# A change to a kernel

A Trainium2 kernel in Tile. Each change is traced through the code before it is run; then its result is given, and at the end why.

## The inputs

From the reference program:

~~~python
D_MODEL = 1024
BATCH = 1
SEQ = 1024
DEPTH = 1
GRID_W = 64
CTX_LEN = 256
LRU_WIDTH = 1024
LRU_HEADS = 8
LRU_HEAD_DIM = LRU_WIDTH // LRU_HEADS
LRU_C = 8.0
CONV_WIDTH = 4
CONV_PAD_LEFT = 2
CONV_PAD_RIGHT = CONV_WIDTH - 1 - CONV_PAD_LEFT
FOURIER_WIDTH = 512
FOURIER_GROUPS = 4
FOURIER_GROUP_DIM = FOURIER_WIDTH // FOURIER_GROUPS
N_BRANCHES = 2
IN_COLS = 2 * LRU_WIDTH + FOURIER_WIDTH + N_BRANCHES * D_MODEL
D_FF = 4 * D_MODEL
N_MOD = 6
EPS = 1e-6
POS_MAX_PERIOD = 10000.0
kernel_name = "hybrid_rglru_fnet_dit_block"
_drawn_inputs = setup_inputs
def setup_inputs(seed: int = 0) -> dict:
    key = jax.random.key(seed)
    ks = jax.random.split(key, 24)
    f32 = jnp.float32
    nrm = lambda k, shape, fan_in: jax.random.normal(k, shape, f32) * (fan_in ** -0.5)
    u = jax.random.uniform(ks[12], (DEPTH, 2, LRU_WIDTH), f32, minval=0.9, maxval=0.999)
    s = u ** (1.0 / LRU_C)
    lam = jnp.log(s) - jnp.log1p(-s)
    return {
        "x": jax.random.normal(ks[0], (BATCH, SEQ, D_MODEL), f32),
        "c": jax.random.normal(ks[1], (BATCH, D_MODEL), f32),
        "ctx": jax.random.normal(ks[2], (BATCH, CTX_LEN, D_MODEL), f32),
        "c_ctx": jax.random.normal(ks[3], (D_MODEL,), f32),
        "w_mod": nrm(ks[4], (DEPTH, D_MODEL, N_MOD * D_MODEL), D_MODEL),
        "b_mod": 0.01 * jax.random.normal(ks[5], (DEPTH, N_MOD * D_MODEL), f32),
        "g_mix": 1.0 + 0.05 * jax.random.normal(ks[6], (DEPTH, D_MODEL), f32),
        "w_in": nrm(ks[7], (DEPTH, D_MODEL, IN_COLS), D_MODEL),
        "conv_w": nrm(ks[8], (DEPTH, CONV_WIDTH, LRU_WIDTH), CONV_WIDTH),
        "conv_b": 0.01 * jax.random.normal(ks[9], (DEPTH, LRU_WIDTH), f32),
        "w_a": nrm(ks[10], (DEPTH, 2, LRU_HEADS, LRU_HEAD_DIM, LRU_HEAD_DIM), LRU_HEAD_DIM),
        "b_a": 0.01 * jax.random.normal(ks[11], (DEPTH, 2, LRU_WIDTH), f32),
        "w_x": nrm(ks[13], (DEPTH, 2, LRU_HEADS, LRU_HEAD_DIM, LRU_HEAD_DIM), LRU_HEAD_DIM),
        "b_x": 0.01 * jax.random.normal(ks[14], (DEPTH, 2, LRU_WIDTH), f32),
        "lam": lam,
        "w_lru_out": nrm(ks[15], (DEPTH, LRU_WIDTH, D_MODEL), LRU_WIDTH),
        "w_f_out": nrm(ks[16], (DEPTH, FOURIER_WIDTH, D_MODEL), FOURIER_WIDTH),
        "w_out": nrm(ks[17], (DEPTH, D_MODEL, D_MODEL), D_MODEL),
        "g_mlp": 1.0 + 0.05 * jax.random.normal(ks[18], (DEPTH, D_MODEL), f32),
        "w1": nrm(ks[19], (DEPTH, D_MODEL, D_FF), D_MODEL),
        "w2": nrm(ks[20], (DEPTH, D_FF, D_MODEL), D_FF),
        "g_final": 1.0 + 0.05 * jax.random.normal(ks[21], (D_MODEL,), f32),
    }
def setup_inputs(seed=0):
    import zlib
    import numpy as np
    out = dict(_drawn_inputs(seed))
    spreads = {}
    factors = {'conv_b': 4.135, 'b_a': 55.934, 'b_x': 22.208}
    for name, (base, spread) in spreads.items():
        noise = np.random.default_rng([zlib.crc32(name.encode()), seed]).standard_normal(out[name].shape)
        drawn = base * np.exp(spread * noise) if base else spread * noise
        out[name] = __import__('jax').numpy.asarray(drawn.astype(out[name].dtype))
    for name, factor in factors.items():
        out[name] = (out[name] * factor).astype(out[name].dtype)
    return out
~~~

## The kernel

This version passes the check below. Parts that the changes do not touch are left out, as marked.

~~~python
import math
from contextlib import ExitStack, contextmanager
import numpy as np
import concourse.bass as bass
import concourse.tile as tile
from concourse import mybir
from concourse._compat import with_exitstack
from concourse.masks import make_identity
F32 = mybir.dt.float32
F32R = mybir.dt.float32r
BF16 = mybir.dt.bfloat16
I32 = mybir.dt.int32
AF = mybir.ActivationFunctionType
ALU = mybir.AluOpType
P = 128
D = 1024
T = 1024
TC = 256
TL = T + TC
KT = 8
FF = 4096
HB = 512
NK = 258
PAGE = 1032
EPS = 1e-6
PRIO = 600
GC0 = math.sqrt(2.0 / math.pi)
GC1 = GC0 * 0.044715
V_C, V_CC, V_GMIX, V_GMLP, V_CW, V_CB, V_BA, V_BX, V_LAM = 0, 8, 16, 24, 32, 64, 72, 88, 104
V_SH1, V_SC1, V_SH2, V_SC2 = 120, 128, 136, 144
NV = 152
WIN_UY, WIN_UF, WIN_GA, WIN_GB = 8, 16, 20, 28
def f32(ap):
    return ap.bitcast(F32)
@with_exitstack
def block_kernel(es: ExitStack, tc: tile.TileContext, a, out):
    nc = tc.nc
    V, S, PE, G = nc.vector, nc.scalar, nc.tensor, nc.gpsimd
    dma = nc.sync.dma_start
    const = es.enter_context(tc.tile_pool(name="const", bufs=1))
    wp = es.enter_context(tc.tile_pool(name="wp", bufs=4))
    sm = es.enter_context(tc.tile_pool(name="sm", bufs=4))
    pg = es.enter_context(tc.tile_pool(name="pg", bufs=24))
    pools = {}
    def psum_pool(name, bufs):
        if "open" in pools:
            pools["open"].__exit__(None, None, None)
        pools["open"] = tc.tile_pool(name=name, bufs=bufs, space=bass.MemoryType.PSUM, reuse_waits="tile")
        pools["psum"] = pools["open"].__enter__()
    psum_pool("psum", 3)
    es.callback(lambda: pools["open"].__exit__(None, None, None))
    dram = es.enter_context(tc.tile_pool(name="dram", bufs=1, space=bass.MemoryType.DRAM))
    uid = [0]
    def nm(s):
        uid[0] += 1
        return f"{s}_{uid[0]}"
    def page(shape, dt=F32, pool=None, tag="s"):
        return (pool or pg).tile(shape, dt, tag=tag, name=nm("pg"))
    def mm_ps():
        return pools["psum"].tile([P, 1024], F32, tag="mm", name=nm("mm"))
    def sm_ps():
        return pools["psum"].tile([P, HB], F32, tag="sm", name=nm("smp"), bufs=2)
    def bank():
        return pools["psum"].tile([P, HB], F32, tag="bk", name=nm("bk"))
    def wr_tile():
        return wp.tile([P, 1024], F32, tag="wr", name=nm("wr"))
    def tiny(w, dt=F32):
        return sm.tile([P, 32], dt, tag="tiny", name=nm("tiny"), bufs=12)[:, 0:w]
    def split(src, hi, lo):
        return S.activation(hi, src, AF.Copy), V.tensor_tensor(lo, src, f32(hi), ALU.subtract)
    @contextmanager
    def after(*ops):
        with ExitStack() as st:
            for o in ops:
                st.enter_context(tc.issue_after(o.ins))
            yield
    class Stream:
        def __init__(self, items):
            self.items, self.raw, self.done, self.i = items, [], [], 0
        def take(self, prio=PRIO):
            if prio is not None:
                with tc.high_priority(offset=prio):
                    self.ahead()
            w = self.done[self.i]
            self.done[self.i] = None
            self.i += 1
            return w
        def ahead(self, split_to=None, load_to=None):
# ... lines 89 to 93 left out
            while len(self.done) < min(self.i + 3 if split_to is None else split_to, len(self.items)):
                j = len(self.done)
                r, shape = self.raw[j], self.items[j][1]
                h, l = (wp.tile([P, 1024], F32R, tag=t, name=nm(t), bufs=n)[:, 0:shape[1] * shape[2]]
# ... lines 98 to 104 left out
    order = [(a["win"][WIN_UF + g], W8) for g in range(4)]
# ... lines 106 to 114 left out
    def passes(w, x):
        return ((w[0], x[0]), (w[0], x[1]), (w[1], x[0]))
    ident = const.tile([P, P], F32, name="ident")
    make_identity(nc, ident)
    ones = const.tile([P, 1], F32, name="ones")
    V.memset(ones, 1.0)
    eps = const.tile([P, 1], F32, name="eps")
    V.memset(eps, EPS)
    pv = const.tile([P, NV], F32, name="pv")
    half = const.tile([P, 48], F32, name="half")
    def col(i, t=pv):
        return t[:, i:i + 1]
# ... lines 127 to 143 left out
    silu = const.tile([P, 16], F32, name="silu")
    gb = const.tile([P, 16], F32, name="gb")
    lneg = const.tile([P, 16], F32, name="lneg")
    lhalf = const.tile([P, 16], F32, name="lhalf")
    def prep_lam():
        lam = pv[:, V_LAM:V_LAM + 16]
        ab, z, d, s2, acc = tiny(16), tiny(16), tiny(16), tiny(16), tiny(16)
        V.scalar_tensor_tensor(ab, lam, -1.0, lam, ALU.mult, ALU.max)
        S.activation(z, ab, AF.Exp, scale=-1.0)
# ... lines 153 to 165 left out
    def rstd(ss):
        r = tiny(ss.shape[1])
        S.activation(r, ss, AF.Sqrt, scale=1.0 / D, bias=eps)
        V.reciprocal(r, r)
        return r
    def square_sum(src, dst):
        j = sm.tile([P, 1024], BF16, tag="jk", name=nm("jk"), bufs=2)
        S.activation(j[:, 0:src.shape[1]], src, AF.Square, accum_out=dst)
    ga_d = dram.tile([KT, P, T], F32, name="ga_d")
    z_d = dram.tile([KT, P, T], F32, name="z_d")
    gt_d = dram.tile([2, D], F32, name="gt_d")
    gyb_d = dram.tile([KT, P, T], F32, name="gyb_d")
    x2_d = dram.tile([KT, P, D], F32, name="x2_d")
    act_d = dram.tile([FF // P, P, T], F32, name="act_d")
    mod = const.tile([P, 64], F32, name="mod")
    M_SH1, M_GS1, M_SHC, M_GSC, M_SH2, M_GS2 = 0, 8, 16, 24, 32, 40
    gacc, nacc = const.tile([P, D], F32, name="gacc"), [0]
    def gemv_load(kp, new):
        wm = [new([P, 2, 4 * P]) for _ in range(4)]
        for i in range(4):
            dma(wm[i], a["wm0"][kp, :, 2 * i:2 * i + 2, :])
        return wm
    def gemv_acc(wm, which, acc=None, ks=range(KT)):
        if acc is None:
            acc = gacc[:, 4 * P * (nacc[0] % 2):4 * P * (nacc[0] % 2 + 1)]
            nacc[0] += 1
        for k in ks:
            sc = col(8 * which + k, silu)
            w = wm[k // 2][:, k % 2, :]
            if k == 0:
                V.tensor_scalar(acc, w, sc, None, ALU.mult)
            else:
                V.scalar_tensor_tensor(acc, w, sc, acc, ALU.mult, ALU.add)
        return acc
    def gemv_cols(kp, which, acc, ps=None):
        ps = sm_ps() if ps is None else ps
        for j in range(4):
            PE.matmul(ps[:, j:j + 1], acc[:, P * j:P * (j + 1)], ones, start=True, stop=True)
        b, kt = (M_SH1, M_SHC)[which] + 2 * kp, 2 * kp
        d = mod[:, b + 8:b + 10]
        V.tensor_tensor(mod[:, b:b + 2], ps[:, 0:4:2], pv[:, V_SH1 + kt:V_SH1 + kt + 2], ALU.add)
        V.tensor_tensor(d, ps[:, 1:4:2], pv[:, V_GMIX + kt:V_GMIX + kt + 2], ALU.mult)
        V.tensor_tensor(d, d, gb[:, kt:kt + 2], ALU.add)
    class Gemvs:
        def __init__(self):
            self.order, self.k, self.acc = [1, 2, 0, 3], 0, gacc
        def steps(self, n, last=None):
            if self.k == KT:
                self.reduce()
            with after(*([last] if last else [])):
                for k in range(self.k, self.k + n):
                    w = wr_tile()
                    dma(w, a["wm1"][k, :, self.order[0] * D:(self.order[0] + 1) * D])
                    if k == 0:
                        V.tensor_scalar(self.acc, w, col(k, silu), None, ALU.mult)
                    else:
                        V.scalar_tensor_tensor(self.acc, w, col(k, silu), self.acc, ALU.mult, ALU.add)
                    self.k = k + 1
        def reduce(self):
            c0 = self.order.pop(0)
            self.k = 0
            if c0 in (0, 3):
                self.rows(c0 // 3)
            else:
                self.cols(c0)
        def rows(self, i):
            br = wr_tile()
            dma(br[0:1], a["brow"][i:i + 1])
            for h in range(2):
                s = slice(h * HB, (h + 1) * HB)
                ps = sm_ps()
                PE.matmul(ps[0:1], ones, self.acc[:, s], start=True, stop=True)
                V.tensor_tensor(br[0:1, s], br[0:1, s], ps[0:1], ALU.add)
            dma(gt_d[i:i + 1], br[0:1])
        def cols(self, c0):
            ps = sm_ps()
            for k in range(KT):
                PE.matmul(ps[:, k:k + 1], self.acc[:, k * P:(k + 1) * P], ones, start=True, stop=True)
            if c0 == 1:
                V.tensor_tensor(mod[:, M_SH2:M_SH2 + 8], ps[:, 0:8], pv[:, V_SH2:V_SH2 + 8], ALU.add)
            else:
                d = mod[:, M_GS2:M_GS2 + 8]
                V.tensor_tensor(d, ps[:, 0:8], pv[:, V_GMLP:V_GMLP + 8], ALU.mult)
                V.tensor_tensor(d, d, gb[:, 8:16], ALU.add)
# ... lines 250 to 252 left out
    a64 = const.tile([P, 2, 2, NK], F32R, tag="gt", name="a64")
    def lat_mm(ps, w, k):
        for i, (l, r) in enumerate(passes(w, hT[k])):
            for h in range(2):
                PE.matmul(ps[:, h * HB:(h + 1) * HB], l[:, k, :], r[:, h * HB:(h + 1) * HB],
                          start=k == 0 and i == 0, stop=k == KT - 1 and i == 2)
    def mm_lat(prio=PRIO):
        w = weights.take(prio)
        ps = mm_ps()
        for k in range(KT):
            lat_mm(ps, w, k)
        return ps
    with tc.tile_pool(name="xp", bufs=16, reuse_waits="tile") as xp:
        def xpage(shape, dt=F32):
            return page(shape, dt, xp, "x")
# ... lines 268 to 291 left out
        def add_pos(i):
            V.tensor_tensor(xs[i][:, 0:HB], xs[i][:, 0:HB], pos[i], ALU.add)
            V.tensor_tensor(xs[i][:, HB:D], xs[i][:, HB:D], ec2, ALU.add)
            square_sum(xs[i], ss[:, i:i + 1])
            rs.append(tiny(1))
            S.activation(rs[i], ss[:, i:i + 1], AF.Sqrt, scale=1.0 / D, bias=eps)
        def normalise(i):
            V.reciprocal(rs[i], rs[i])
            if i % 2 == 0 or i == KT - 1:
                S.activation(xs[i], xs[i], AF.Copy, scale=rs[i])
            else:
                V.tensor_scalar(xs[i], xs[i], rs[i], None, ALU.mult)
        def transposed(kt):
            pss = [sm_ps() for _ in range(2)]
            for h in range(2):
                for i in range(4):
                    PE.transpose(pss[h][:, i * P:(i + 1) * P], xs[4 * h + i][:, kt * P:(kt + 1) * P], ident)
            return pss
        def modulate(kt, pss, between=None):
            hf = xpage([P, T])
            for h in range(2):
                s = slice(h * HB, (h + 1) * HB)
                S.activation(hf[:, s], pss[h], AF.Identity, scale=col(M_GS1 + kt, mod), bias=col(M_SH1 + kt, mod))
                if between:
                    split(hf[:, s], *(t[:, s] for t in hT[kt]))
                    between(h)
            if not between:
                split(hf, *hT[kt])
# ... lines 320 to 343 left out
            def uf_mm(kt, gs=range(3)):
                for g in gs:
                    lat_mm(psf[g], wuf[g], kt)
# ... lines 347 to 366 left out
        def merge_gate(m, new=xpage):
            ps = mm_lat()
            g = new([P, T])
            S.activation(g, ps, AF.Tanh, scale=0.5)
            dma(ga_d[m], g)
        dcs = sm.tile([P, 130], F32, tag="dcs", name="dcs", bufs=1)
        dma(dcs, a["dcs"])
        dch = sm.tile([P, 130], F32R, tag="dch", name="dch", bufs=1)
        dcl = sm.tile([P, 130], F32R, tag="dcl", name="dcl", bufs=1)
        split(dcs, dch, dcl)
        tab = []
        def load_tab(i):
            r = page([P, 2, 2, NK], F32, xp, "x")
            dma(r, a["tab"][i])
            h, l = page([P, 2, 2, NK], F32R, xp, "x"), page([P, 2, 2, NK], F32R, xp, "x")
            split(r, h, l)
            tab.append((h, l, r))
        e256 = sm.tile([P, 2, 2], F32, tag="e256", name="e256", bufs=1)
        pq = [[page([P, 4, 256], F32R, xp, "x") for _ in range(2)] for _ in range(2)]
        p64 = sm.tile([P, 4, 4], F32, tag="p64", name="p64", bufs=1)
        def fourier_in(psu):
            u = xpage([P, T])
            S.activation(u, psu, AF.Copy)
            return u
# ... lines 391 to 421 left out
        def load_ctx():
            sc_ = tiny(2)
            for i in range(2):
                xt = xpage([P, D])
                dma(xt, a["ctx"][i * P:(i + 1) * P])
                square_sum(xt, sc_[:, i:i + 1])
                xcn.append(xt)
            r = rstd(sc_)
            for i in range(2):
                S.activation(xcn[i], xcn[i], AF.Copy, scale=r[:, i:i + 1])
        def ctx_in(kt):
            ps = sm_ps()
            for i in range(2):
                PE.transpose(ps[:, i * P:(i + 1) * P], xcn[i][:, kt * P:(kt + 1) * P], ident)
            hf = sm.tile([P, TC], F32, tag="jk", name=nm("hfc"), bufs=2)
            S.activation(hf, ps[:, 0:TC], AF.Identity, scale=col(M_GSC + kt, mod), bias=col(M_SHC + kt, mod))
            split(hf, hC[kt // 4][0][:, kt % 4, :], hC[kt // 4][1][:, kt % 4, :])
# ... lines 439 to 462 left out
        es256 = sm.tile([P, 3], F32, tag="es256", name="es256", bufs=1)
        V.tensor_copy(es256[:, 0:2], pse[:, 0:2])
        V.tensor_copy(es256[0:4, 2:3], pse[0:4, 2:3])
        ps = mm_ps()
# ... lines 467 to 495 left out
    with tc.tile_pool(name="lp", bufs=14, reuse_waits="tile") as lp:
        def lt(dt=F32, n=TL):
            return lp.tile([P, n], dt, tag="l" if n == TL else "t", name=nm("l"), bufs=12 if n == TL else 2)
        def conv(hd):
            w = weights.take()
            ps, pc = mm_ps(), sm_ps()
            for k in range(KT):
                lat_mm(ps, w, k)
                for i, (l, r) in enumerate(passes(w, hC[k // 4])):
                    PE.matmul(pc[:, 0:TC], l[:, k, :], r[:, k % 4, :],
                              start=k == 0 and i == 0, stop=k == KT - 1 and i == 2)
            with tc.high_priority(offset=150):
                return conv_out(hd, ps, pc)
        def conv_out(hd, ps, pc):
            xc = lt()
            for src, o0, n in ((ps, 0, T), (pc, T, TC)):
                dst = xc[:, o0:o0 + n]
                S.activation(dst, src[:, 0:n], AF.Identity, scale=col(V_CW + 16 + hd), bias=col(V_CB + hd))
                for k, d0, d1, s0 in ((0, 2, n, 0), (1, 1, n, 0), (3, 0, n - 1, 1)):
                    V.scalar_tensor_tensor(dst[:, d0:d1], src[:, s0:s0 + d1 - d0], col(V_CW + 8 * k + hd),
                                           dst[:, d0:d1], ALU.mult, ALU.add)
            xh, xl = lt(F32R), lt(F32R)
            split(xc, xh, xl)
            return xc, xh, xl
        def gates(hd, xc, xh, xl):
            w = weights.take()
            tt = []
# ... lines 523 to 563 left out
        def gelu_out(hd, y):
            ps = mm_lat(PRIO if hd + 1 < KT else None)
            t = lt(n=T)
            S.activation(t, ps, AF.Square, scale=math.sqrt(GC1))
            V.scalar_tensor_tensor(t, t, GC0, ps, ALU.add, ALU.mult)
            S.activation(t, t, AF.Tanh)
            V.scalar_tensor_tensor(t, t, 1.0, ps, ALU.add, ALU.mult)
            V.scalar_tensor_tensor(t, t, 0.5, y, ALU.mult, ALU.mult)
            if hd + 1 < KT:
                dma(z_d[hd], t)
            return t
        def fourier_out(m):
# ... lines 576 to 597 left out
            U, W = uv
# ... lines 599 to 624 left out
        def load_z(k):
            hi, lo = page([P, T], F32R), page([P, T], F32R)
            r = wr_tile()
            dma(r, z_d[k])
            split(r, hi, lo)
            return hi, lo
# ... lines 631 to 644 left out
        hi, lo = page([P, T], F32R), page([P, T], F32R)
        split(t, hi, lo)
        zlast = (hi, lo)
    with tc.tile_pool(name="yp", bufs=17, reuse_waits="tile") as yp:
        def ypage(shape, dt=F32):
            return page(shape, dt, yp, "y")
        z += [load_z(k) for k in range(4, KT - 1)]
        z.append(zlast)
        gt = const.tile([P, D], F32, tag="gt", name="gt1")
        dma(gt, gt_d[0].partition_broadcast(P))
        def load_split(src, hi, lo, gate=None):
            r = wr_tile()[:, 0:src.shape[1]]
            dma(r, src)
            if gate is not None:
                V.tensor_tensor(r, r, gate, ALU.mult)
            split(r, hi, lo)
        def load_wo(dh, k):
            s = slice(dh * HB, (dh + 1) * HB)
            t = (page if dh else ypage)([P, 2, HB], F32R)
            load_split(a["w_out"][k * P:(k + 1) * P, s], t[:, 0], t[:, 1])
            return t
        merged, wo = [], [[], []]
        def merge_mm(ps, w, k0, k1):
            for k in range(k0, k1):
                for i, (l, r) in enumerate(passes(w, z[k])):
                    for h in range(2):
                        PE.matmul(ps[:, h * HB:(h + 1) * HB], l[:, k, :], r[:, h * HB:(h + 1) * HB],
                                  start=k == 0 and i == 0, stop=k == KT - 1 and i == 2)
        def merge_out(m, ps):
            gm, gy = (wr_tile() for _ in range(2))
            dma(gm, ga_d[m])
            dma(gy, gyb_d[m])
            V.scalar_tensor_tensor(gm, gm, 1.0, ps, ALU.add, ALU.mult)
            V.tensor_tensor(gy, gy, gm, ALU.add)
            pool = page if m < 4 else ypage
            hi, lo = pool([P, T], F32R), pool([P, T], F32R)
            S.activation(hi, gy, AF.Copy, scale=0.5)
            V.scalar_tensor_tensor(lo, gy, 0.5, f32(hi), ALU.mult, ALU.subtract)
            merged.append((hi, lo))
# ... lines 684 to 694 left out
        x2 = [page([P, D]) for _ in range(KT)]
# ... lines 696 to 698 left out
        def norm_tile(i):
            square_sum(x2[i], ss2[:, i:i + 1])
            r = rstd(ss2[:, i:i + 1])
            xn[i] = ypage([P, D])
            V.tensor_scalar(xn[i], x2[i], r, None, ALU.mult)
            dma(x2_d[i], x2[i])
        def norm_block(kt, h, dst, on_vector, ps):
            for i in range(4):
                PE.transpose(ps[:, i * P:(i + 1) * P], xn[4 * h + i][:, kt * P:(kt + 1) * P], ident)
            if on_vector:
                V.tensor_scalar(dst, ps, col(M_GS2 + kt, mod), col(M_SH2 + kt, mod), ALU.mult, ALU.add)
            else:
                S.activation(dst, ps, AF.Identity, scale=col(M_GS2 + kt, mod), bias=col(M_SH2 + kt, mod))
        hf, tb = [], {n: [None] * 4 for n in ("b11", "b21", "b22", "t1", "t2", "t3", "t4")}
        def norm_half0():
            for k in range(4):
                hf.append(page([P, 2, HB]))
                for j in range(2):
                    norm_block(k + 4 * j, 0, hf[k][:, j], j == 1, sm_ps())
                    t = ypage([P, 2, HB], F32R)
                    split(hf[k][:, j], t[:, 0], t[:, 1])
                    tb[("b11", "b21")[j]][k] = (t[:, 0], t[:, 1])
# ... lines 721 to 737 left out
        def out_mm(ps, dh, i, k0, k1):
            for k in range(k0, k1):
                m = [t[:, i * P:(i + 1) * P] for t in merged[k]]
                for j, (l, r) in enumerate(passes(m, (wo[dh][k][:, 0], wo[dh][k][:, 1]))):
                    PE.matmul(ps, l, r, start=k == 0 and j == 0, stop=k == KT - 1 and j == 2)
        for i in range(KT):
            dma(x2[i], a["x"][i * P:(i + 1) * P])
        for dh in range(2):
            s = slice(dh * HB, (dh + 1) * HB)
            pss = []
            def out_ps():
                t = mm_ps()
                pss.extend([t[:, 0:HB], t[:, HB:2 * HB]])
# ... lines 751 to 755 left out
            for i in range(KT):
# ... lines 757 to 760 left out
                g = sm.tile([P, HB], F32, tag="jk", name=nm("g"), bufs=2)
                if dh == 0:
# ... lines 763 to 767 left out
                    if i >= 2:
                        wo[1].append(load_wo(1, i - 2))
                    if i == KT - 1:
                        wo[1] += [load_wo(1, k) for k in (6, 7)]
                with tc.high_priority(offset=150 if dh else 0):
                    V.tensor_tensor(g, pss[i], gt[:, s], ALU.mult)
                    V.tensor_tensor(x2[i][:, s], x2[i][:, s], g, ALU.add)
                if dh == 1:
                    norm_tile(i)
# ... lines 777 to 779 left out
        gt2 = const.tile([P, D], F32, tag="gt", name="gt2")
        dma(gt2, gt_d[1].partition_broadcast(P))
        NE = 4
        class Pair:
            def __init__(self, n):
                self.n, self.w = n, {}
            def load(self):
                self.r = [wr_tile() for _ in range(2)]
                for j, r in enumerate(self.r):
                    dma(r, a["w1"][2 * self.n + j])
            def early_top(self, new):
                r = wr_tile()
                dma(r, a["w1"][2 * self.n])
                self.put(r, ("a11", "a12"), new([P, 2 * HB], F32R), new([P, 2 * HB], F32R))
            def put(self, src, names, hi, lo):
                split(src, hi, lo)
                for j, n in enumerate(names):
                    self.w[n] = tuple(t[:, j * HB:(j + 1) * HB] for t in (hi, lo))
            def hl(self):
                return tuple(wp.tile([P, 1024], F32R, tag=t, name=nm(t), bufs=3) for t in ("wh", "wl"))
            def top(self):
                self.put(self.r[0], ("a11", "a12"), *self.hl())
            def sums13(self):
                self.x = [ypage([P, 2 * HB]) for _ in range(2)]
                (a11, a12), (a21, a22) = ([r[:, j * HB:(j + 1) * HB] for j in range(2)] for r in self.r)
                self.q = a11, a12, a21, a22
                V.tensor_tensor(self.x[0][:, 0:HB], a21, a22, ALU.add)
                V.tensor_tensor(self.x[1][:, 0:HB], a11, a21, ALU.subtract)
            def sums24(self):
                a11, a12, a21, a22 = self.q
                V.tensor_tensor(self.x[0][:, HB:], self.x[0][:, 0:HB], a11, ALU.subtract)
                V.tensor_tensor(self.x[1][:, HB:], a12, self.x[0][:, HB:], ALU.subtract)
            def s12(self):
                self.put(self.x[0], ("s1", "s2"), *self.hl())
            def s34(self):
                self.put(self.x[1], ("s3", "s4"), *self.hl())
            def last(self):
                t = ypage([P, 2 * HB], F32R)
                self.put(self.q[3], ("a22",), t[:, 0:HB], t[:, HB:])
            def mm(self, ps, wn, tn, first):
                for k in range(4):
                    w = [t[:, k * P:(k + 1) * P] for t in self.w[wn]]
                    for i, (l, r) in enumerate(passes(w, tb[tn][k])):
                        PE.matmul(ps, l, r, start=first and k == 0 and i == 0, stop=k == 3 and i == 2,
                                  skip_group_check=not first)
            def p1(self, new=page):
                self.A = bank()
                self.mm(self.A, "a11", "b11", True)
                self.f1 = new([P, T])
                self.e = None if self.n < NE else ypage([P, 2 * HB])
                self.p = self.f1[:, HB:] if self.e is None else self.e[:, 0:HB]
                S.activation(self.p, self.A, AF.Copy)
            def p2(self):
                self.mm(self.A, "a12", "b21", False)
                S.activation(self.f1[:, 0:HB], self.A, AF.Relu)
            def p6(self):
                self.B = bank()
                self.e = ypage([P, 2 * HB]) if self.e is None else self.e
                self.mm(self.B, "s2", "t2", True)
                V.tensor_tensor(self.e[:, HB:], self.p, self.B, ALU.add)
            def p5(self):
                self.C = bank()
                self.mm(self.C, "s1", "t1", True)
            def p7(self):
                self.f2 = page([P, T])
                self.mm(self.B, "s3", "t3", False)
                V.tensor_tensor(self.f2[:, HB:], self.p, self.B, ALU.add)
                V.tensor_tensor(self.f2[:, HB:], self.f2[:, HB:], self.C, ALU.add)
            def p4(self):
                self.mm(self.B, "a22", "t4", False)
            def out4(self):
                V.tensor_tensor(self.f2[:, 0:HB], self.p, self.B, ALU.add)
                self.put_out(self.f2, 1)
            def p3(self):
                self.mm(self.C, "s4", "b22", False)
            def out3(self):
                V.tensor_tensor(self.f1[:, HB:], self.e[:, HB:], self.C, ALU.add)
                self.put_out(self.f1, 0)
            def put_out(self, t, j):
                V.scalar_tensor_tensor(t, t, 0.0, t, ALU.max, ALU.mult)
                dma(act_d[2 * self.n + j], t)
        def halves(ps):
            return ps[:, 0:HB], ps[:, HB:2 * HB]
        def finish(i):
            square_sum(x2[i], ssf[:, i:i + 1])
            r = rstd(ssf[:, i:i + 1])
            V.scalar_tensor_tensor(x2[i], x2[i], r, gfin, ALU.mult, ALU.mult)
            dma(out[i * P:(i + 1) * P], x2[i])
        class Mlp2:
            CHUNKS, NPL = ((0, 5), (5, 5), (10, 4)), 2
            SRC = {"x": (0, 0, 1, 1), "y": (1, 0, 0, 1), "z": (1, 1, 0, 0), "w": (0, 1, 1, 0)}
            RING = ("wr",) * 4 + ("y",) * 3 + ("wh", "wl") * 3 + ("s",) * 4
            def __init__(self):
                self.units = [(c, u) for c in range(len(self.CHUNKS)) for u in range(7)]
                self.src = [{n: [None] * g for n in "xyzws"} for _, g in self.CHUNKS]
                self.op, self.ps, self.acc, self.slot = {}, {}, [[] for _ in range(7)], 0
            def ring(self):
                tag = self.RING[self.slot % len(self.RING)]
                self.slot += 1
                if tag in ("y", "s"):
                    return (ypage if tag == "y" else page)([P, 2 * HB], F32R)
                return wp.tile([P, 2 * HB], F32R, tag=tag, name=nm(tag), bufs=4 if tag == "wr" else 3)
            def load(self, c, names, new=page, ks=None):
                n0, g = self.CHUNKS[c]
                for k in ks or range(g):
                    for n in names:
                        r, ca, cb, d = self.SRC[n]
                        t = self.src[c][n][k] = new([P, 2 * HB])
                        f = 2 * (n0 + k)
                        dma(t[:, 0:HB], act_d[f + ca][:, r * HB:(r + 1) * HB])
                        dma(t[:, HB:], a["w2"][(f + cb) * P:(f + cb + 1) * P, d * HB:(d + 1) * HB])
            def split(self, i):
                if i >= len(self.units):
                    return
                c, u = self.units[i]
                p, self.op[i] = self.src[c], []
                for k in range(self.CHUNKS[c][1]):
                    hi, lo = self.ring(), self.ring()
                    if u == 0:
                        split(p["x"][k][:, 0:HB], hi[:, 0:HB], lo[:, 0:HB])
                        split(p["z"][k][:, HB:], hi[:, HB:], lo[:, HB:])
                    else:
                        split(p["_syyzwx"[u]][k], hi, lo)
                    self.op[i].append((hi, lo))
            def sums(self, i):
                if i >= len(self.units):
                    return
                c, u = self.units[i]
                p = self.src[c]
                for k in range(self.CHUNKS[c][1]):
                    x, y, z, w = (p[n][k] for n in "xyzw")
                    if u == 1:
                        p["s"][k] = page([P, 2 * HB])
                        V.tensor_tensor(p["s"][k], x, y, ALU.subtract)
                    elif u == 2:
                        V.tensor_tensor(y, y, z, ALU.add)
                    elif u == 3:
                        V.tensor_tensor(y, y, x, ALU.subtract)
                    elif u == 4:
                        G.tensor_tensor(z[:, HB:], w[:, HB:], y[:, HB:], ALU.subtract)
                    elif u == 5:
                        G.tensor_tensor(x[:, 0:HB], w[:, 0:HB], y[:, 0:HB], ALU.subtract)
            def mm(self, i):
                self.ps[i] = [mm_ps() for _ in range(2)]
                op, t = self.op.pop(i), [h for ps in self.ps[i] for h in halves(ps)]
                for k, hl in enumerate(op):
                    for j in range(4):
                        m = [q[:, j * P:(j + 1) * P] for q in hl]
                        for n, (l, r) in enumerate(passes(m, [q[:, HB:] for q in hl])):
                            PE.matmul(t[j], l, r, start=k == 0 and n == 0, stop=k == len(op) - 1 and n == 2)
            def evac(self, i):
                if i < 0:
                    return
                c, u = self.units[i]
                for j, ps in enumerate(self.ps.pop(i)):
                    if c == 0:
                        self.acc[u].append(ypage([P, 2 * HB]))
                        S.activation(self.acc[u][j], ps, AF.Copy)
                    else:
                        V.tensor_tensor(self.acc[u][j], self.acc[u][j], ps, ALU.add)
            def begin(self):
                self.load(0, "xz", ypage, range(2))
                self.load(0, "xz", page, range(2, 5))
                self.split(0)
                self.load(0, "y")
                self.sums(1)
            def comb(self, d, s0, s1, op):
                for j in range(2):
                    V.tensor_tensor(self.acc[d][j], self.acc[s0][j], self.acc[s1][j], op)
            def gate(self, u, d):
                for j in range(2):
                    t = self.acc[u][j].rearrange("p (a b) -> p a b", b=HB)
                    for h in range(2):
                        G.tensor_tensor(t[:, h], t[:, h], gt2[:, d * HB:(d + 1) * HB], ALU.mult)
            def plain(self, f):
                ra, rw = page([P, T]), page([P, D])
                dma(ra, act_d[f])
                dma(rw, a["w2"][f * P:(f + 1) * P])
                G.tensor_tensor(rw, rw, gt2, ALU.mult)
                t = [page([P, T], F32R) for _ in range(4)]
                split(ra, t[0], t[1])
                split(rw, t[2], t[3])
                self.pl.append((t[:2], t[2:]))
            def run(self):
                nu, nc_, self.pl = len(self.units), len(self.CHUNKS), []
                f0 = 2 * sum(self.CHUNKS[-1])
                for i, (c, u) in enumerate(self.units):
                    self.evac(i - 1)
                    if u == 1:
                        self.load(c, "w")
                    if u >= 4 and c + 1 < nc_:
                        self.load(c + 1, "xyz"[u - 4])
                    self.split(i + 1)
                    self.sums(i + 2)
                    if c + 1 == nc_ and u >= 3:
                        self.plain(f0 + u - 3)
                    self.mm(i)
                order = (4, 5, 6, 7, 0, 1, 2, 3)
                Q1, Q7, Q5, Q6, Q4, Q2, Q3 = range(7)
                for j in range(KT):
                    x2[j] = wp.tile([P, D], F32, tag=self.RING[(0, 1, 2, 3, 7, 8, 9, 10)[j]], name=nm("x2"),
                                    bufs=4 if j < 4 else 3)
                    dma(x2[j], x2_d[j])
                dma(gfin, a["g_final"].partition_broadcast(P))
                self.comb(Q6, Q6, Q1, ALU.add)
                self.comb(Q7, Q6, Q7, ALU.subtract)
                self.comb(Q4, Q4, Q7, ALU.add)
                self.gate(Q4, 0)
                self.comb(Q7, Q5, Q7, ALU.subtract)
                self.gate(Q7, 1)
                self.comb(Q2, Q2, Q1, ALU.add)
                self.gate(Q2, 0)
                self.comb(Q5, Q5, Q6, ALU.subtract)
                self.evac(nu - 1)
                self.comb(Q3, Q3, Q5, ALU.add)
                self.gate(Q3, 1)
                C = ((Q2, Q3), (Q4, Q7))
                for n, i in enumerate(order):
                    for h in range(2):
                        s = slice(h * HB, (h + 1) * HB)
                        t = self.acc[C[i // 4][h]][i % 4 // 2][:, i % 2 * HB:(i % 2 + 1) * HB]
                        V.tensor_tensor(x2[i][:, s], x2[i][:, s], t, ALU.add)
                    if n < KT - 1:
                        ps = mm_ps()
                        self.plain_mm(halves(ps), i, (0, 1))
                        V.tensor_tensor(x2[i], x2[i], ps, ALU.add)
                    else:
                        self.last = i, [mm_ps()[:, 0:HB] for _ in range(2)]
                        for h in range(2):
                            self.plain_mm(self.last[1], i, (h,))
                    if n:
                        finish(order[n - 1])
            def plain_mm(self, ps, i, hs):
                for f, (av, wv) in enumerate(self.pl):
                    for j, (l, r) in enumerate(passes([t[:, i * P:(i + 1) * P] for t in av], wv)):
                        for h in hs:
                            PE.matmul(ps[h], l, r[:, h * HB:(h + 1) * HB],
                                      start=f == 0 and j == 0, stop=f == 2 * self.NPL - 1 and j == 2)
        ssf, gfin, mlp2 = tiny(8), gacc, Mlp2()
        NP = FF // P // 2
        pr = [Pair(n) for n in range(NP)]
        with tc.high_priority(offset=PRIO):
            pr[0].load()
            pr[0].top()
            pr[0].sums13()
# ... lines 1025 to 1029 left out
        with tc.manual_schedule(engines={mybir.EngineType.PE, mybir.EngineType.DVE, mybir.EngineType.Activation}):
# ... lines 1031 to 1047 left out
            for n in range(NP):
                c, nx, early = pr[n], pr[n + 1] if n + 1 < NP else None, n < NE
                if not early:
                    c.p1()
                if n > NE:
                    pr[n - 1].out4()
                c.p6()
                if n and early:
                    pr[n - 1].out3()
                if nx:
                    nx.sums24()
                c.p5()
                if nx:
                    nx.s12()
                c.p7()
                if early:
                    if n + 1 == NE:
                        nx.top()
                    else:
                        nx.s34()
                        nx.last()
                    c.p4()
                    c.p3()
# ... lines 1071 to 1073 left out
                else:
# ... lines 1075 to 1078 left out
                    c.out3()
                if nx and n + 1 >= NE:
                    nx.s34()
                    nx.last()
                if n + 2 < NP:
                    pr[n + 2].load()
                    pr[n + 2].sums13()
                if not early:
                    c.p4()
            mlp2.begin()
            pr[NP - 1].out4()
            psum_pool("psum2", 4)
            mlp2.run()
        i, psl = mlp2.last
        hs = (slice(0, HB), slice(HB, D))
        xg = ypage([P, D])
        st = tiny(2)
        for h, s in enumerate(hs):
            V.tensor_tensor(x2[i][:, s], x2[i][:, s], psl[h], ALU.add)
            square_sum(x2[i][:, s], st[:, h:h + 1])
            V.tensor_tensor(xg[:, s], x2[i][:, s], gfin[:, s], ALU.mult)
        V.tensor_tensor(ssf[:, i:i + 1], st[:, 0:1], st[:, 1:2], ALU.add)
        r = rstd(ssf[:, i:i + 1])
        V.tensor_scalar(xg[:, hs[0]], xg[:, hs[0]], r, None, ALU.mult)
        S.activation(xg[:, hs[1]], xg[:, hs[1]], AF.Copy, scale=r)
        for s in hs:
            dma(out[i * P:(i + 1) * P, s], xg[:, s])
def _sincos(pos, dim):
    half = dim // 2
    freqs = np.exp(np.float32(-math.log(10000.0)) * np.arange(half, dtype=np.float32) / np.float32(half))
    ang = pos.astype(np.float32)[:, None] * freqs[None, :].astype(np.float32)
    return np.concatenate([np.sin(ang), np.cos(ang)], axis=-1).astype(np.float32)
def _tables():
# ... lines 1112 to 1114 left out
    c["pos"] = np.concatenate([np.repeat(c["er"], 64, 0), np.tile(ec, (16, 1))], 1)
# ... lines 1116 to 1138 left out
def _pages(w):
    k, n = w.shape
    return w.reshape(k // P, P, n // P, P).transpose(2, 1, 0, 3)
# ... lines 1142 to 1160 left out
    wl = wf[:, 0:64]
    wr = np.concatenate([np.zeros_like(wf[:, 0:1]), wf[:, :64:-1]], 1)
# ... lines 1163 to 1170 left out
def kernel(**inputs):
# ... lines 1172 to 1176 left out
    for n, v in arrays.items():
        feed[f"in_{n}"] = v
        aps[n] = nc.dram_tensor(f"in_{n}", v.shape, mybir.dt.from_np(v.dtype), kind="ExternalInput").ap()
    out = nc.dram_tensor("out", (T, D), F32, kind="ExternalOutput").ap()
# ... lines 1181 to 1185 left out
~~~

## The check

Each version is built for the chip and then run in the instruction-level simulator with its race detector on. The run must end, and the outputs must be finite and agree with the reference within bounds. A version can fail by a data race, a semaphore race, a deadlock, NaN or inf, wrong values, a read of memory that it has not written, or a refusal by the build. The simulator fills memory that was never written with NaN and refuses most reads of bytes that still belong to an earlier tile. Tile gives a tile its slot at its first write; tiles of one tag take their slots in the order in which the code first writes them, while other ready work may be reordered; a deadlock over slots is found when the kernel is built. The race detector takes semaphore waits and drains, with what follows from them, as order. Queue order serves between TensorE's matmuls and transposes, except in the row-tile case below; on another engine it does not order a compute instruction's write after an earlier compute instruction's read, whatever the distance. It also counts as data races, when nothing orders them, two engines on one PSUM bank and 32-partition quadrant, reads included; two matmuls from different row tiles of one tiling mode into one bank and quadrant; and two Pool instructions in which different Q7 cores both read or both write the same 16 partitions, the cores being counted from each operand's start partition. A wait on an engine's compute instruction covers its earlier compute instructions. Most reads of SBUF or PSUM bytes last written under another tensor's name are refused, padding included.

## Change 1, to the kernel above

~~~diff
--- before.py
+++ after.py
@@ -782,7 +782,7 @@
         NE = 4
         class Pair:
             def __init__(self, n):
-                self.n, self.w = n, {}
+                self.n, self.w, self.f2 = n, {}, None
             def load(self):
                 self.r = [wr_tile() for _ in range(2)]
                 for j, r in enumerate(self.r):
@@ -841,7 +841,7 @@
                 self.C = bank()
                 self.mm(self.C, "s1", "t1", True)
             def p7(self):
-                self.f2 = page([P, T])
+                self.f2 = page([P, T]) if self.f2 is None else self.f2
                 self.mm(self.B, "s3", "t3", False)
                 V.tensor_tensor(self.f2[:, HB:], self.p, self.B, ALU.add)
                 V.tensor_tensor(self.f2[:, HB:], self.f2[:, HB:], self.C, ALU.add)
@@ -868,11 +868,14 @@
         class Mlp2:
             CHUNKS, NPL = ((0, 5), (5, 5), (10, 4)), 2
             SRC = {"x": (0, 0, 1, 1), "y": (1, 0, 0, 1), "z": (1, 1, 0, 0), "w": (0, 1, 1, 0)}
-            RING = ("wr",) * 4 + ("y",) * 3 + ("wh", "wl") * 3 + ("s",) * 4
+            RING = ("wr",) * 4 + ("y",) * 6 + ("wh", "wl") * 3 + ("s",)
+            PAGE = "_yyxzwy"
+            ACC = ((0, 0), (1, 1), (0, 1), (0, 1), (1, 1), (0, 0), (1, 0))
+            ON, SUB = (2, 3, 4, 6), (2, 4)
             def __init__(self):
                 self.units = [(c, u) for c in range(len(self.CHUNKS)) for u in range(7)]
-                self.src = [{n: [None] * g for n in "xyzws"} for _, g in self.CHUNKS]
-                self.op, self.ps, self.acc, self.slot = {}, {}, [[] for _ in range(7)], 0
+                self.src = [{n: [None] * g for n in "xyzw"} for _, g in self.CHUNKS]
+                self.op, self.ps, self.acc, self.slot, self.pl = {}, {}, {}, 0, []
             def ring(self):
                 tag = self.RING[self.slot % len(self.RING)]
                 self.slot += 1
@@ -885,130 +888,114 @@
                     for n in names:
                         r, ca, cb, d = self.SRC[n]
                         t = self.src[c][n][k] = new([P, 2 * HB])
-                        f = 2 * (n0 + k)
-                        dma(t[:, 0:HB], act_d[f + ca][:, r * HB:(r + 1) * HB])
-                        dma(t[:, HB:], a["w2"][(f + cb) * P:(f + cb + 1) * P, d * HB:(d + 1) * HB])
-            def split(self, i):
+                        self.load_act(t, c, k, r, ca)
+                        f = 2 * (n0 + k) + cb
+                        dma(t[:, HB:], a["w2"][f * P:(f + 1) * P, d * HB:(d + 1) * HB])
+            def load_act(self, t, c, k, r, ca):
+                dma(t[:, 0:HB], act_d[2 * (self.CHUNKS[c][0] + k) + ca][:, r * HB:(r + 1) * HB])
+            def split(self, i, ks=None):
                 if i >= len(self.units):
                     return
                 c, u = self.units[i]
-                p, self.op[i] = self.src[c], []
-                for k in range(self.CHUNKS[c][1]):
+                p, op = self.src[c], self.op.setdefault(i, [])
+                for k in ks or range(self.CHUNKS[c][1]):
                     hi, lo = self.ring(), self.ring()
                     if u == 0:
                         split(p["x"][k][:, 0:HB], hi[:, 0:HB], lo[:, 0:HB])
                         split(p["z"][k][:, HB:], hi[:, HB:], lo[:, HB:])
                     else:
-                        split(p["_syyzwx"[u]][k], hi, lo)
-                    self.op[i].append((hi, lo))
+                        split(p[self.PAGE[u]][k], hi, lo)
+                    op.append((hi, lo))
             def sums(self, i):
                 if i >= len(self.units):
                     return
                 c, u = self.units[i]
-                p = self.src[c]
-                for k in range(self.CHUNKS[c][1]):
-                    x, y, z, w = (p[n][k] for n in "xyzw")
+                for k in range(self.CHUNKS[c][1] if 1 <= u <= 5 else 0):
+                    x, y, z, w = (self.src[c][n][k] for n in "xyzw")
+                    (xl, _), (yl, yr), (zl, zr), (wl, wr) = map(halves, (x, y, z, w))
                     if u == 1:
-                        p["s"][k] = page([P, 2 * HB])
-                        V.tensor_tensor(p["s"][k], x, y, ALU.subtract)
+                        V.tensor_tensor(y, y, z, ALU.add)
                     elif u == 2:
-                        V.tensor_tensor(y, y, z, ALU.add)
+                        V.tensor_tensor(y, y, x, ALU.subtract)
                     elif u == 3:
-                        V.tensor_tensor(y, y, x, ALU.subtract)
+                        V.tensor_tensor(xl, wl, yl, ALU.subtract)
                     elif u == 4:
-                        G.tensor_tensor(z[:, HB:], w[:, HB:], y[:, HB:], ALU.subtract)
+                        V.tensor_tensor(zl, zl, yl, ALU.subtract)
+                        V.tensor_tensor(zr, yr, zr, ALU.subtract)
                     elif u == 5:
-                        G.tensor_tensor(x[:, 0:HB], w[:, 0:HB], y[:, 0:HB], ALU.subtract)
+                        V.tensor_tensor(yr, wr, yr, ALU.subtract)
+                        self.load_act(y, c, k, 1, 1)
             def mm(self, i):
-                self.ps[i] = [mm_ps() for _ in range(2)]
+                c, u = self.units[i]
+                self.ps[i] = self.ps[i - 2] if u in self.ON else [mm_ps() for _ in range(2)]
                 op, t = self.op.pop(i), [h for ps in self.ps[i] for h in halves(ps)]
                 for k, hl in enumerate(op):
                     for j in range(4):
                         m = [q[:, j * P:(j + 1) * P] for q in hl]
                         for n, (l, r) in enumerate(passes(m, [q[:, HB:] for q in hl])):
-                            PE.matmul(t[j], l, r, start=k == 0 and n == 0, stop=k == len(op) - 1 and n == 2)
+                            PE.matmul(t[j], l, r, start=u not in self.ON and k == 0 and n == 0,
+                                      stop=k == len(op) - 1 and n == 2, skip_group_check=u in self.ON)
             def evac(self, i):
                 if i < 0:
                     return
                 c, u = self.units[i]
-                for j, ps in enumerate(self.ps.pop(i)):
-                    if c == 0:
-                        self.acc[u].append(ypage([P, 2 * HB]))
-                        S.activation(self.acc[u][j], ps, AF.Copy)
+                d = self.ACC[u]
+                for j, ps in enumerate(self.ps[i]):
+                    if (d, j) not in self.acc:
+                        t = self.acc[d, j] = ypage([P, 2 * HB])
+                        S.activation(t, ps, AF.Copy, scale=-1.0 if u in self.SUB else 1.0)
                     else:
-                        V.tensor_tensor(self.acc[u][j], self.acc[u][j], ps, ALU.add)
+                        t = self.acc[d, j]
+                        V.tensor_tensor(t, t, ps, ALU.subtract if u in self.SUB else ALU.add)
             def begin(self):
-                self.load(0, "xz", ypage, range(2))
-                self.load(0, "xz", page, range(2, 5))
-                self.split(0)
-                self.load(0, "y")
-                self.sums(1)
-            def comb(self, d, s0, s1, op):
-                for j in range(2):
-                    V.tensor_tensor(self.acc[d][j], self.acc[s0][j], self.acc[s1][j], op)
-            def gate(self, u, d):
-                for j in range(2):
-                    t = self.acc[u][j].rearrange("p (a b) -> p a b", b=HB)
-                    for h in range(2):
-                        G.tensor_tensor(t[:, h], t[:, h], gt2[:, d * HB:(d + 1) * HB], ALU.mult)
+                with tc.high_priority(offset=PRIO):
+                    self.load(0, "xz", ypage, range(3))
+                    self.load(0, "xz", page, range(3, 5))
+                    self.load(0, "y")
             def plain(self, f):
                 ra, rw = page([P, T]), page([P, D])
                 dma(ra, act_d[f])
                 dma(rw, a["w2"][f * P:(f + 1) * P])
-                G.tensor_tensor(rw, rw, gt2, ALU.mult)
                 t = [page([P, T], F32R) for _ in range(4)]
                 split(ra, t[0], t[1])
                 split(rw, t[2], t[3])
                 self.pl.append((t[:2], t[2:]))
             def run(self):
-                nu, nc_, self.pl = len(self.units), len(self.CHUNKS), []
+                nu, last = len(self.units), len(self.CHUNKS) - 1
                 f0 = 2 * sum(self.CHUNKS[-1])
                 for i, (c, u) in enumerate(self.units):
                     self.evac(i - 1)
-                    if u == 1:
-                        self.load(c, "w")
-                    if u >= 4 and c + 1 < nc_:
-                        self.load(c + 1, "xyz"[u - 4])
+                    if u >= 3 and c < last:
+                        self.load(c + 1, "xzyw"[u - 3])
                     self.split(i + 1)
                     self.sums(i + 2)
-                    if c + 1 == nc_ and u >= 3:
+                    if u >= 3 and c == last:
                         self.plain(f0 + u - 3)
                     self.mm(i)
-                order = (4, 5, 6, 7, 0, 1, 2, 3)
-                Q1, Q7, Q5, Q6, Q4, Q2, Q3 = range(7)
                 for j in range(KT):
-                    x2[j] = wp.tile([P, D], F32, tag=self.RING[(0, 1, 2, 3, 7, 8, 9, 10)[j]], name=nm("x2"),
-                                    bufs=4 if j < 4 else 3)
+                    tag = ("wr",) * 4 + ("wh", "wl") * 2
+                    x2[j] = wp.tile([P, D], F32, tag=tag[j], name=nm("x2"), bufs=4 if j < 4 else 3)
                     dma(x2[j], x2_d[j])
                 dma(gfin, a["g_final"].partition_broadcast(P))
-                self.comb(Q6, Q6, Q1, ALU.add)
-                self.comb(Q7, Q6, Q7, ALU.subtract)
-                self.comb(Q4, Q4, Q7, ALU.add)
-                self.gate(Q4, 0)
-                self.comb(Q7, Q5, Q7, ALU.subtract)
-                self.gate(Q7, 1)
-                self.comb(Q2, Q2, Q1, ALU.add)
-                self.gate(Q2, 0)
-                self.comb(Q5, Q5, Q6, ALU.subtract)
                 self.evac(nu - 1)
-                self.comb(Q3, Q3, Q5, ALU.add)
-                self.gate(Q3, 1)
-                C = ((Q2, Q3), (Q4, Q7))
-                for n, i in enumerate(order):
-                    for h in range(2):
-                        s = slice(h * HB, (h + 1) * HB)
-                        t = self.acc[C[i // 4][h]][i % 4 // 2][:, i % 2 * HB:(i % 2 + 1) * HB]
-                        V.tensor_tensor(x2[i][:, s], x2[i][:, s], t, ALU.add)
-                    if n < KT - 1:
-                        ps = mm_ps()
+                hs = (slice(0, HB), slice(HB, D))
+                for i in range(KT):
+                    z = [self.acc[(i // 4, h), i % 4 // 2][:, i % 2 * HB:(i % 2 + 1) * HB] for h in range(2)]
+                    if i < KT - 1:
+                        ps, t = mm_ps(), ypage([P, D])
                         self.plain_mm(halves(ps), i, (0, 1))
-                        V.tensor_tensor(x2[i], x2[i], ps, ALU.add)
+                        for h, s in enumerate(hs):
+                            V.tensor_tensor(t[:, s], z[h], ps[:, s], ALU.add)
+                        V.tensor_tensor(t, t, gt2, ALU.mult)
+                        V.tensor_tensor(x2[i], x2[i], t, ALU.add)
                     else:
                         self.last = i, [mm_ps()[:, 0:HB] for _ in range(2)]
-                        for h in range(2):
+                        for h, s in enumerate(hs):
+                            V.tensor_tensor(z[h], z[h], gt2[:, s], ALU.mult)
+                            V.tensor_tensor(x2[i][:, s], x2[i][:, s], z[h], ALU.add)
                             self.plain_mm(self.last[1], i, (h,))
-                    if n:
-                        finish(order[n - 1])
+                    if i:
+                        finish(i - 1)
             def plain_mm(self, ps, i, hs):
                 for f, (av, wv) in enumerate(self.pl):
                     for j, (l, r) in enumerate(passes([t[:, i * P:(i + 1) * P] for t in av], wv)):
@@ -1059,6 +1046,9 @@
                 c.p5()
                 if nx:
                     nx.s12()
+                else:
+                    c.f2 = page([P, T])
+                    mlp2.begin()
                 c.p7()
                 if early:
                     if n + 1 == NE:
@@ -1085,8 +1075,11 @@
                     pr[n + 2].sums13()
                 if not early:
                     c.p4()
-            mlp2.begin()
+            mlp2.load(0, "w")
+            mlp2.split(0, range(2))
             pr[NP - 1].out4()
+            mlp2.split(0, range(2, 5))
+            mlp2.sums(1)
             psum_pool("psum2", 4)
             mlp2.run()
         i, psl = mlp2.last
@@ -1094,7 +1087,8 @@
         xg = ypage([P, D])
         st = tiny(2)
         for h, s in enumerate(hs):
-            V.tensor_tensor(x2[i][:, s], x2[i][:, s], psl[h], ALU.add)
+            V.tensor_tensor(xg[:, s], psl[h], gt2[:, s], ALU.mult)
+            V.tensor_tensor(x2[i][:, s], x2[i][:, s], xg[:, s], ALU.add)
             square_sum(x2[i][:, s], st[:, h:h + 1])
             V.tensor_tensor(xg[:, s], x2[i][:, s], gfin[:, s], ALU.mult)
         V.tensor_tensor(ssf[:, i:i + 1], st[:, 0:1], st[:, 1:2], ALU.add)
~~~

### Trace

1. Hunks in order.
 - `Pair.__init__` and `p7`: `f2` may be made early (tag "s").
 - `Mlp2` constants: `RING` becomes wr×4, y×6, wh/wl×3, s×1, still 17; new `PAGE`, `ACC`, `ON`, `SUB`.
 - `load`/`load_act`: the same slices of `act_d` and `w2`.
 - `split(i, ks)`: a partial range of k, pages chosen by `PAGE`.
 - `sums`: new in-place sums, all on the Vector engine, plus a reload of y's left half.
 - `mm`: units 2, 3, 4 and 6 accumulate in the PSUM tiles of unit i-2.
 - `evac`: 8 accumulator tiles (tag y) instead of 14.
 - `begin`: high-priority loads, moved before the last `p7`; x and z use 6 y and 4 s tiles, y uses 5 s.
 - `plain`, `run` and the tail: the gate by `gt2` is applied after the sum; the order is 0..7.

2. Algebra, old code first. From `SRC`: x=(A11,B22), y=(A21,B12), z=(A22,B11'), w=(A12,B21'). The old unit 2 forms B12+B11', where Winograd needs B12-B11. The old code passes, and its combinations close for B11' and B21' of either sign; below, B11 and B21 are only names for -B11' and -B21', so the d=0 results carry a minus. `_arrays` is left out. With that naming the old results are -C11, C12, -C21, C22.

3. New units, run by hand:
 - unit 0: A11·B11' = -P1.
 - sums 1: y=(A21+A22, B12-B11)=(S1,T1); unit 1 = P5.
 - sums 2: y=y-x=(S2,-T2); unit 2 = -P6.
 - sums 3: xl=A12-S2=S4; unit 3 = S4·B22 = P3.
 - sums 4: zl=A22-S2=A11-A21=S3; zr=-T2+B11=B12-B22=-T3; unit 4 = -P7.
 - unit 5: w = -P2.
 - sums 5: yr=-B21+T2=T4, and `load_act(y, c, k, 1, 1)` puts A22 on the left; unit 6 = P4.

4. What PSUM then holds: unit 2 on unit 0 gives -(P1+P6)=-U2. Unit 3 on unit 1 gives P5+P3. Unit 4 gives -U2-P7=-U3. Unit 6 gives -U3+P4=-C21. Evacuation: (0,0) = -P1-P2 = -C11; (0,1) = U2 (subtracted) + P5+P3 = C12; (1,1) = P5+U3 = C22; (1,0) = -C21. All four match step 2, with the same signs. Chunks 1 and 2 add linearly.

5. Does any sum overwrite a page before its split? At trip i, `split(i + 1)` precedes `sums(i + 2)`. i=0: split y (S1), then y becomes S2. i=1: split y, then xl changes. i=2: split x, then z changes. i=3: split z, then y's right half and reload. i=4: split w. i=5: split y. i=6: split x left and z right of the next chunk, then its y+z. At i=6 w was loaded just before `sums` unpacks it, so `halves` never meets None. For chunk 0, `mlp2.load(0, "w")` precedes `mlp2.sums(1)`.

6. The reload writes yl by DMA while Vector instructions read yl earlier (zl, xl) and the splits of unit 2 read it. These are accesses to one tile, so the generated waits order them. The split at i=5 reads it after the DMA. Closed.

7. PSUM bits: is a matmul with `start=False` safe after `stop=True` and after reads by other engines? The Trainium skill's PSUM page states that `last_mm` has no effect, that ScalarE and VectorE never change the bits, and that `first_mm` clears its own bank and quadrants only. Each half is one 2 KiB bank of its own. Units 0 and 1 start every bank; no other start lands there before unit 6. `skip_group_check` is set for the continued units.

8. PSUM slots: 4 slots of two banks. Units 0 and 1 hold ab and cd. Unit 5 asks for two new tiles while ab stays open to unit 6. cd is last read by `evac(3)`, emitted at i=4, so it is free. Would slots handed out in strict rotation deadlock? The old accumulators held 14 y slots for the whole run while ring tiles cycled through the other 3, which rotation could not do; slots come from a free pool. Trip 7 takes cd after `evac(5)`, trip 8 takes ab after `evac(6)`. Evacuation always reads the pair that the current `mm` does not write; in-place reuse two units on waits for the earlier evacuation by tile dependency.

9. Tag y, 17 slots. At `begin`, b11 is finished (p1). b21 (4), `e` and the a22 tile remain of the printed holders: 6, plus 6 new = 12. norm_half1 is left out; 4 more would still fit. Trip 0: 6 sources + 6 ring. Trip 2: 6 + 4 accumulators + 6 ring = 16. Trip 3: x was released after split 3, so z 3 + 6 accumulators + 6 ring = 15. End: 8 + 6 = 14, then one `t` per row tile and `xg`. Splits i+1 waiting for ring slots depend only on mm(i), which needs nothing after them.

10. Tag s, 24 slots. `begin` first writes 9 tiles ahead of `f2`, whose first write is in `p7`. If all 20 tb tiles other than b11 and b21 are in s, p6 and p5 release t2 and t1 (8), leaving 12, plus f1: 13. Then 9+1 gives 23, which fits. Later: x1,z1 10 + y0 5 + y1 5 = 20 at i=5, with w0 released after split 5, plus ring 1 or 2. Last chunk, u=3: 12 + 6 for `plain` = 18, u=6: 12+6 plus ring. No cycle.

11. DRAM reads of `begin`: chunk 0 needs `act_d` 0..9, from pairs 0..4, written long before pair 15. `plain` reads 28..31 only after `out4` of pair 15, under tile tracking. Tag wr: the two k of `split(0, range(2))` take 4 ring tiles after the pairs' last use.

12. Final sums: z index `(i // 4, h), i % 4 // 2` with column `i % 2 * HB` matches `halves` in `mm`. (z+ps)·gt2 equals the old z·gt2 + act·(w·gt2). The last row tile adds z·gt2 inside `run` and psl·gt2 in the tail through `xg`, which is then rewritten by the same engine with x2·gfin. Each Vector instruction has one PSUM input at most. `x2` tags equal the old RING picks: wr×4, wh, wl, wh, wl. Removing the Pool instructions removes no needed wait.

13. Weighing: no fault found. The riskiest access is unit 5's new PSUM tiles while ab stays open; it closes by `evac(3)` releasing cd. Next is `f2` behind nine s tiles, at 23 of 24, partly resting on left-out lines. The forecast is a pass.

Verdict before the run: it passes the check (chance of passing: 86 in 100).

### Result

The version passed the check. It also gave the right result on a Trainium2 chip.

## Why change 1 passed

A near version deadlocked:

~~~text
DeadlockException: Deadlock detected!
Tile pg_1170_8020 (needed by I-8021, InstDMACopy from kernel.py::895) is waiting for a slot of tag 's' of pool 'pg' (bufs=24); all of that tag's slots are held by pg_1158_7984, pg_1159_7987, pg_1160_7990, pg_1161_7993, pg_1162_7996, pg_1163_7999, pg_1164_8002, pg_1165_8005, pg_1166_8008, pg_1167_8011, pg_1168_8014, pg_1169_8017, pg_856_5941, pg_859_5948, pg_860_5949, pg_871_6005, pg_874_6012, pg_875_6013, pg_886_6069, pg_889_6076, pg_890_6077, pg_901_6133, pg_904_6140, pg_905_6141.
If the tiles on a line above must be live at the same time, raise bufs= for their tag or give some of them another tag.
[cut]
~~~

From that version to this one:

~~~diff
--- before.py
+++ after.py
@@ -783,5 +783,5 @@
         class Pair:
             def __init__(self, n):
-                self.n, self.w = n, {}
+                self.n, self.w, self.f2 = n, {}, None
             def load(self):
                 self.r = [wr_tile() for _ in range(2)]
@@ -842,5 +842,5 @@
                 self.mm(self.C, "s1", "t1", True)
             def p7(self):
-                self.f2 = page([P, T])
+                self.f2 = page([P, T]) if self.f2 is None else self.f2
                 self.mm(self.B, "s3", "t3", False)
                 V.tensor_tensor(self.f2[:, HB:], self.p, self.B, ALU.add)
@@ -953,5 +953,4 @@
                     self.load(0, "xz", page, range(3, 5))
                     self.load(0, "y")
-                    self.load(0, "w")
             def plain(self, f):
                 ra, rw = page([P, T]), page([P, D])
@@ -1049,4 +1048,5 @@
                     nx.s12()
                 else:
+                    c.f2 = page([P, T])
                     mlp2.begin()
                 c.p7()
@@ -1076,4 +1076,5 @@
                 if not early:
                     c.p4()
+            mlp2.load(0, "w")
             mlp2.split(0, range(2))
             pr[NP - 1].out4()
~~~

The easiest place to break is tag "s" (24 slots) around the last pair's `p7`. `begin()` first writes its tiles there before `self.f2` is written: x and z for k 3 and 4 (4 tiles) and y (5), so 9. The message shows 12 older tiles, in four groups of three, holding slots. 12 + 9 = 21; `f2` makes 22 and `f1` 23.

The near version also had `self.load(0, "w")` in `begin()`. That makes 14 new tiles. Twelve of them (`pg_1158_7984` to `pg_1169_8017`) filled the tag, and `pg_1170_8020`, w's fourth tile, waited.

The older twelve are likely operands that the last pair still multiplies. `p4` and `p3` continue in `self.B` and `self.C`, which `p7` must first read into `f2`, and `f2` comes after the w tiles in first-write order. Why `p7`'s own matmuls on t3 freed nothing in time is not settled by the message; `norm_half1` is left out.

In this version `mlp2.load(0, "w")` stands after the loop, behind the last `c.p4()`. The deciding rule comes from the checker's description: a slot is given at first write, in code order within a tag. By it, `c.f2 = page([P, T])` before `begin()` takes no slot; the moved w load is the protection. That load moved without the `f2` lines: not run.

The trace in hindsight. The forecast was right. Step 10 decided it: 9 tiles ahead of `f2`, 12 older ones, a peak of 23 of 24. The message confirms the 12, which the step reached by supposing where the left-out `norm_half1` puts its tiles.

One detail in step 10 is false: "leaving 12, plus f1: 13". For the last pair `p1` writes `self.e`, and `f1` is first written in `p2`, so 12 were held before `begin()`, as the message's 12 + 12 shows. The total of 23 stands.

Step 7 also says too much with "no other start lands there before unit 6". Unit 5 is not in `ON`, so its matmuls start a group, and with four slots they take the banks of unit 1, as step 8 itself has it. This is harmless, because unit 3 is the last to continue in those banks and `evac(3)` has read them. The banks of unit 0, which stay open to unit 6, see no other start.

Step 2 rested on the left-out `_arrays` for the signs; the chip's right result supports the PSUM continuation of step 7.

To carry over. When loads are moved ahead of the last users of a full tag, count that tag's slots in order of first write, including outputs written after the loads; an earlier `tile()` call reserves nothing.
